# A change to a kernel

A Trainium2 kernel in raw Bass for eight cores. Each change is traced through the code before it is run; then its result is given, and at the end why.

## The inputs

From the reference program:

~~~python
D_MODEL = 1024
BATCH = 8
SEQ = 4096
DEPTH = 1
DEC_BATCH = 128
DEC_SEQ = 8
PAST_LEN = 16384
PAGE_SIZE = 128
MIX_WIDTH = D_MODEL
HG_WIDTH = MIX_WIDTH // 2
HG_EXPAND = 128
HG_HEADS = HG_WIDTH // HG_EXPAND
HG_DK = HG_EXPAND
HG_DV = HG_WIDTH // HG_HEADS
HG_CHUNK = 32
SWA_WIDTH = MIX_WIDTH - HG_WIDTH
SWA_HEAD_DIM = 64
SWA_Q_HEADS = SWA_WIDTH // SWA_HEAD_DIM
SWA_KV_HEADS = 2
SWA_GROUP = SWA_Q_HEADS // SWA_KV_HEADS
WINDOW = 128
SWA_SCALE = SWA_HEAD_DIM ** -0.5
D_FF = 4 * D_MODEL
EPS = 1e-6
IN_SPLITS = (HG_WIDTH, HG_WIDTH, HG_WIDTH, HG_WIDTH,
             SWA_Q_HEADS * SWA_HEAD_DIM, SWA_KV_HEADS * SWA_HEAD_DIM, SWA_KV_HEADS * SWA_HEAD_DIM)
N_IN = sum(IN_SPLITS)
kernel_name = 'hymba_hgrn2_swa_sink_decoder_step'
def setup_inputs(seed: int = 0) -> dict:
    key = jax.random.key(seed)
    ks = jax.random.split(key, 16)
    WB = min(WINDOW, PAST_LEN)
    nrm = jax.random.normal
    f32 = jnp.float32
    return {
        'x_prompt': nrm(ks[0], (BATCH, SEQ, D_MODEL), f32),
        'x_sample': nrm(ks[1], (DEC_BATCH, DEC_SEQ, D_MODEL), f32),
        'state_hgrn': 0.5 * nrm(ks[2], (DEPTH, DEC_BATCH, HG_HEADS, HG_DK, HG_DV), f32),
        'cache_swa_k': nrm(ks[3], (DEPTH, DEC_BATCH, WB, SWA_KV_HEADS, SWA_HEAD_DIM), f32),
        'cache_swa_v': nrm(ks[4], (DEPTH, DEC_BATCH, WB, SWA_KV_HEADS, SWA_HEAD_DIM), f32),
        'ln_mix': 1.0 + 0.02 * nrm(ks[5], (DEPTH, D_MODEL), f32),
        'w_in': nrm(ks[6], (DEPTH, D_MODEL, N_IN), f32) * D_MODEL ** -0.5,
        'lb_logits': 0.1 * nrm(ks[7], (DEPTH + 1, HG_HEADS * HG_DK), f32),
        'hg_norm': 1.0 + 0.02 * nrm(ks[8], (DEPTH, HG_DV), f32),
        'sinks': nrm(ks[9], (DEPTH, SWA_Q_HEADS), f32),
        'w_out': nrm(ks[10], (DEPTH, MIX_WIDTH, D_MODEL), f32) * MIX_WIDTH ** -0.5,
        'ln_mlp': 1.0 + 0.02 * nrm(ks[11], (DEPTH, D_MODEL), f32),
        'w_up': nrm(ks[12], (DEPTH, D_MODEL, D_FF), f32) * D_MODEL ** -0.5,
        'w_down': nrm(ks[13], (DEPTH, D_FF, D_MODEL), f32) * D_FF ** -0.5,
        'ln_final': 1.0 + 0.02 * nrm(ks[14], (D_MODEL,), f32),
    }
~~~

## The kernel

This version passes the check below. Parts that the changes do not touch are left out, as marked.

~~~python
import os
import numpy as np
import concourse.bass as bass
import concourse.mybir as mybir
from concourse.bass_utils import run_bass_kernel_spmd
F32 = mybir.dt.float32
BF16 = mybir.dt.bfloat16
AF = mybir.ActivationFunctionType
ALU = mybir.AluOpType
NCORES = 8
D = 1024
NT = 32
G = 4
NG = NT // G
NSLOT = 5
NCH = 24
EPS = 1e-6
W_DENSE = 0.25
W_ATT = 1.6
W_OUT = 0.6
W_WAIT = 3.0
W_SEQ = 1.2
PACE = 1.04
LEAD = 5
RIDE = 3
class Buf:
    __slots__ = ("ap", "w", "r", "al")
    def __init__(self, ap):
        self.ap = ap
        self.w = None
        self.r = {}
        self.al = ()
    def __getitem__(self, k):
        return self.ap[k]
class Eng:
    def __init__(self, h, semname):
        self.h = h
        self.semname = semname
        self.n = 0
        self.waited = {}
class Prog:
    def __init__(self, nc):
        self.nc = nc
        self.sems = {}
        self.dcnt = {}
        self.E = {}
        for name, h in (("pe", nc.tensor), ("act", nc.scalar), ("dve", nc.vector),
                        ("pool", nc.gpsimd), ("sp", nc.sync)):
            self.sems["e_" + name] = nc.alloc_semaphore("e_" + name)
            self.E[name] = Eng(h, "e_" + name)
    def dsem(self, name):
        if name not in self.sems:
            self.sems[name] = self.nc.alloc_semaphore(name)
            self.dcnt[name] = 0
        return name
    def _wait(self, e, tok):
        if tok is None:
            return
        sn, v = tok
        if e is self.E["pe"] and sn == "e_pe":
            return
        if e.waited.get(sn, 0) >= v:
            return
        e.h.wait_ge(self.sems[sn], v)
        e.waited[sn] = v
    def _deps(self, e, reads, writes):
        for b in reads:
            self._wait(e, b.w)
        for b in writes:
            self._wait(e, b.w)
            for sn, v in b.r.items():
                self._wait(e, (sn, v))
            for o in b.al:
                self._wait(e, o.w)
                for sn, v in o.r.items():
                    self._wait(e, (sn, v))
    @staticmethod
    def _mark(tok, reads, writes):
        sn, v = tok
        for b in reads:
            if b.r.get(sn, 0) < v:
                b.r[sn] = v
        for b in writes:
            b.w = tok
            b.r = {}
    def op(self, en, fns, reads=(), writes=()):
# ... lines 87 to 94 left out
        e.n += 1
        tok = (e.semname, e.n)
        self._mark(tok, reads, writes)
        return tok
    def dma(self, out, in_, reads=(), writes=(), sem=None, q="sp"):
        e = self.E[q]
        sem = sem + "_" + q
        self.dsem(sem)
        self._deps(e, reads, writes)
        ins = e.h.dma_start(out=out, in_=in_)
        ins.then_inc(self.sems[sem], 16)
        self.dcnt[sem] += 16
        tok = (sem, self.dcnt[sem])
        self._mark(tok, reads, writes)
        return tok
    def wait_engines(self, waiters, targets):
        for wn in waiters:
            e = self.E[wn]
            for tn in targets:
                t = self.E[tn]
                if t.n > 0:
                    self._wait(e, (t.semname, t.n))
class Carver:
    def __init__(self, pool_ap, nbytes, off=0):
        self.pool = pool_ap
        self.nbytes = nbytes
        self.off = off
        self.spans = []
    def take(self, free_shape, dt, parts=None):
# ... lines 124 to 126 left out
        assert self.off + nb <= self.nbytes, ("carve overflow", self.off, nb, self.nbytes)
        ap = self.pool[:, s:s + nb // 2]
        if dt == F32:
            ap = ap.bitcast(F32)
        if len(free_shape) > 1:
            names = "abcd"[:len(free_shape)]
            ap = ap.rearrange("p (%s) -> p %s" % (" ".join(names), " ".join(names)),
                              **{k: int(v) for k, v in zip(names, free_shape)})
        bufs = [Buf(ap)] if parts is None else [Buf(a) for a in parts(ap)]
        for b in bufs:
            self.spans.append((self.off, self.off + nb, b))
        self.off += (nb + 31) // 32 * 32
        return bufs[0] if parts is None else (bufs, ap)
def share(one, two):
    for a0, a1, a in one.spans:
        for b0, b1, b in two.spans:
            if a0 < b1 and b0 < a1:
                a.al = a.al + (b,)
                b.al = b.al + (a,)
class NS:
    pass
def build_program(worder=None, weights=None):
    record = worder is None
    wsum = {}
    WORDER = [] if record else list(worder)
    nc = bass.Bass("TRN2", target_bir_lowering=False, dynamic_dma_scratch_size=4096)
    P = Prog(nc)
    def din(name, shape, dt=F32):
        return nc.dram_tensor(name, list(shape), dt, kind="ExternalInput").ap()
    def dout(name, shape, dt=F32):
        return nc.dram_tensor(name, list(shape), dt, kind="ExternalOutput").ap()
    x_d = din("x", [NT * 128, D])
    xs_d = din("xs", [128, D])
    st_d = din("st", [16, 4, 128, 128])
    ck_d = din("ck", [16, 128, 128])
    cv_d = din("cv", [16, 128, 128])
    wall_d = din("wall", [NCH, 128, 4096])
# ... lines 164 to 178 left out
    wbf_d = nc.dram_tensor("wbf", [NCH, 128, 4096], BF16).ap()
    final_toks = []
    def wait_final():
        mx = {}
        for sn_, v_ in final_toks:
            mx[sn_] = max(mx.get(sn_, 0), v_)
        for sn_, v_ in mx.items():
            P._wait(P.E["sp"], (sn_, v_))
    def sb(name, free_shape, dt):
        return Buf(nc.alloc_sbuf_tensor("s_" + name, [128] + list(free_shape), dt)[:])
    C = NS()
# ... lines 190 to 213 left out
    NXS = 8
    XR = nc.alloc_sbuf_tensor("XR", [128, NXS * 2048], BF16)
# ... lines 216 to 219 left out
    NST = 8
    stat = [(sb("ssq%d" % i, [1], F32), sb("tv%d" % i, [1], F32), sb("rs%d" % i, [1], F32)) for i in range(NST)]
    class Cols:
        __slots__ = ("ap", "t")
        def __init__(self, ap, cut):
            self.ap = ap
            n = int(ap.shape[2])
            if cut == "cols":
                self.t = [Buf(ap[:, :, j * 128:(j + 1) * 128]) for j in range(n // 128)]
            else:
                self.t = [Buf(ap[:, k, :]) for k in range(8)]
        def __getitem__(self, k):
            return self.ap[k]
    xnT = Cols(sb("xnT", [8, 512], BF16).ap, "cols")
    hnTs = [Cols(sb("hnT%d" % i, [8, 512], BF16).ap, "cols") for i in range(2)]
    NKV = 8
# ... lines 236 to 239 left out
    Sall = nc.alloc_sbuf_tensor("Sst", [128, 512], F32)
    SB = Buf(Sall[:, :])
    S_bf = sb("S_bf", [512], BF16)
    omT = Cols(sb("omT", [8, 512], BF16).ap, "cols")
    aT = Cols(sb("aT", [8, 512], BF16).ap, "rows")
    wring = [sb("wr%d" % i, [8, 512], BF16) for i in range(NSLOT)]
    rl_p = [sb("rl%d" % i, [512], BF16) for i in range(2)]
    MBYTES = 30 * 1024 + 256
    M = nc.alloc_sbuf_tensor("M", [128, MBYTES // 2], BF16)
    UBYTES = 37 * 1024
    U = nc.alloc_sbuf_tensor("U", [128, UBYTES // 2], BF16)
    banks = [Buf(nc.alloc_psum_tensor("pb%d" % i, [128, 512], F32)[:]) for i in range(8)]
    pfreeq = list(range(8))
    def psum():
        assert pfreeq, "out of PSUM banks"
        return banks[pfreeq.pop(0)]
    def pfree(b):
        for i, bb in enumerate(banks):
            if bb is b:
                assert i not in pfreeq
                pfreeq.append(i)
                return
        raise AssertionError("not a bank")
    def pool1(fn, writes, reads=()):
        return P.op("pool", fn, reads=reads, writes=writes)
    cl = [(C.lbl, lbl_d), (C.hgn, hgn_d), (C.sinkT, sinkT_d), (C.esinkB, sinkB_d)]
    def const_loads():
        for b, d_ in cl:
            P.dma(b.ap, d_, writes=[b], sem="cst", q="act")
        ctok = ("cst_act", P.dcnt["cst_act"])
        for b, _ in cl:
            b.w = ctok
    def const_ops():
        pool1(lambda e: e.memset(C.ident[:, :], 0.0), [C.ident])
        pool1(lambda e: e.affine_select(out=C.ident[:, :], in_=C.ident[:, :], pattern=[[-1, 128]], base=0,
                                        channel_multiplier=1, compare_op=ALU.not_equal, fill=1.0), [C.ident])
        pool1(lambda e: e.memset(C.onesm[:, :], 1.0 / 128.0), [C.onesm])
        pool1(lambda e: e.memset(C.ones64[:, :], 1.0), [C.ones64])
        pool1(lambda e: e.memset(C.mhalf[:, :], -0.5), [C.mhalf])
        pool1(lambda e: e.memset(C.epsc[:, :], EPS), [C.epsc])
    def const_masks():
        pool1(lambda e: e.memset(C.smask[:, :], 1.0), [C.smask])
        pool1(lambda e: e.memset(C.smask[:, :].rearrange("p (c t) -> p c t", t=128)[:, :, 0:1], 0.0), [C.smask])
        pool1(lambda e: e.memset(C.swm_cur[:, :], 1.0), [C.swm_cur])
        pool1(lambda e: e.affine_select(out=C.swm_cur[:, :], in_=C.swm_cur[:, :], pattern=[[0, 4], [1, 128]], base=0,
                                        channel_multiplier=-1, compare_op=ALU.is_ge, fill=0.0), [C.swm_cur])
        pool1(lambda e: e.memset(C.swm_prev[:, :], 1.0), [C.swm_prev])
        pool1(lambda e: e.affine_select(out=C.swm_prev[:, :], in_=C.swm_prev[:, :], pattern=[[0, 4], [-1, 128]], base=-1,
                                        channel_multiplier=1, compare_op=ALU.is_ge, fill=0.0), [C.swm_prev])
        pool1(lambda e: e.memset(C.seqmask[:, :], 1.0), [C.seqmask])
        pool1(lambda e: e.affine_select(out=C.seqmask[:, :], in_=C.seqmask[:, :], pattern=[[-8, 16]], base=0,
                                        channel_multiplier=1, compare_op=ALU.is_ge, fill=0.0), [C.seqmask])
        pool1(lambda e: e.affine_select(out=C.seqmask[:, :], in_=C.seqmask[:, :], pattern=[[8, 16]], base=7,
                                        channel_multiplier=-1, compare_op=ALU.is_ge, fill=0.0), [C.seqmask])
        pool1(lambda e: e.memset(vS_all[:, :, :], 1.0), vS_t)
        pool1(lambda e: e.memset(Sall[:, :], 0.0), [SB])
        pool1(lambda e: e.memset(S_bf[:, :], 0.0), [S_bf])
    def const_gates():
# ... lines 298 to 301 left out
             reads=[C.lbl], writes=[C.dl])
        P.op("act", lambda e: e.activation(out=C.lb[:, :], in_=C.dl[:, :], func=AF.Sigmoid), reads=[C.dl], writes=[C.lb])
        P.op("dve", lambda e: e.tensor_scalar(out=C.oml[:, :], in0=C.lb[:, :], scalar1=-1.0, scalar2=1.0, op0=ALU.mult,
                                              op1=ALU.add), reads=[C.lb], writes=[C.oml])
        P.op("dve", lambda e: e.tensor_scalar(out=C.noml[:, :], in0=C.lb[:, :], scalar1=-1.0, scalar2=None, op0=ALU.add),
             reads=[C.lb], writes=[C.noml])
        P.op("dve", lambda e: e.tensor_scalar(out=C.homl[:, :], in0=C.oml[:, :], scalar1=0.5, scalar2=None, op0=ALU.mult),
             reads=[C.oml], writes=[C.homl])
        P.op("dve", lambda e: e.tensor_scalar(out=C.nhoml[:, :], in0=C.oml[:, :], scalar1=-0.5, scalar2=None, op0=ALU.mult),
             reads=[C.oml], writes=[C.nhoml])
        P.op("dve", lambda e: e.tensor_tensor(out=C.bfm[:, :], in0=C.lb[:, :], in1=C.homl[:, :], op=ALU.add),
             reads=[C.lb, C.homl], writes=[C.bfm])
    wslot_free = list(range(NSLOT))
    loaded = {}
    wr = {"next": 0, "use": 0}
    converted = set()
    wbfb = [Buf(None) for _ in range(NCH)]
    stores = []
    straight = []
    casts = []
    hold_back = []
    qc = {"conv": False}
    def store(one):
        cid, s_ = one[0], one[1]
        P.dma(wbf_d[cid], wring[s_].ap.rearrange("p a b -> p (a b)"), reads=[wring[s_]], writes=[wbfb[cid]],
              sem="ws%d" % s_)
    def flush_stores():
        while stores:
            store(stores.pop(0))
    def w_load(l):
        cid = WORDER[l]
        for t_ in [t_ for t_ in stores if wslot_free[0] == t_[1] or t_[0] == cid]:
            stores.remove(t_)
            store(t_)
        s_ = wslot_free.pop(0)
        loaded[l] = s_
        dst = wring[s_].ap.rearrange("p a b -> p (a b)")
        if cid in converted:
            P.dma(dst, wbf_d[cid], reads=[wbfb[cid]], writes=[wring[s_]], sem="wr%d" % s_)
        else:
            converted.add(cid)
            e = P.E["pool"]
            for tok in [hold_back.pop(0)] if hold_back else casts[-2:-1]:
                P._wait(e, tok)
            casts.append(P.dma(dst, wall_d[cid], writes=[wring[s_]], sem="wc%d" % s_, q="pool"))
            stores.append([cid, s_, 10])
    def convert():
        for cid in WORDER[wr["next"]:]:
            if cid not in converted:
                converted.add(cid)
                e = P.E["pool"]
                P._wait(e, ("e_pe", P.E["pe"].n))
                if len(straight) > 1:
                    P._wait(e, straight[-2])
                straight.append(P.dma(wbf_d[cid], wall_d[cid], writes=[wbfb[cid]], sem="cd%d" % (len(straight) % 2),
                                      q="pool"))
                return
    def w_prefetch(most=NCH):
        if record:
            return
        while wslot_free and wr["next"] < len(WORDER) and most > 0:
            w_load(wr["next"])
            wr["next"] += 1
            most -= 1
    tk = {"i": 0, "every": 3}
    def tick():
        tk["i"] += 1
        for t_ in stores:
            t_[2] -= 1
        if stores and stores[0][2] <= 0 and tk["i"] % 3 == 0:
            P._wait(P.E["sp"], ("e_pe", P.E["pe"].n))
            store(stores.pop(0))
        w_prefetch()
        if qc["conv"] and not record and tk["i"] % tk["every"] == 0:
            convert()
    def w_use(cid):
        u = wr["use"]
        wr["use"] += 1
        if record:
            WORDER.append(cid)
        else:
            assert WORDER[u] == cid, (u, cid, WORDER[u])
        if u not in loaded:
            assert wr["next"] == u
            w_load(u)
            wr["next"] += 1
        w_prefetch()
        return wring[loaded[u]], u
    def w_release(u):
        wslot_free.append(loaded.pop(u))
        w_prefetch()
    def carve():
        one = Carver(U[:, :], UBYTES)
        two = Carver(U[:, :], UBYTES)
        K = NS()
# ... lines 397 to 417 left out
        B = NS()
        B.TB = 512
        B.sample = False
        B.qtT = cvr.take([4, 512], BF16)
        B.ktT = cvr.take([4, 512], BF16)
# ... lines 423 to 429 left out
        T = NS()
        T.TB = 128
        T.sample = True
        B.sg4 = K.sg4
        B.G = K
        T.G = K
# ... lines 436 to 438 left out
        A = NS()
        A.TB = 512
        A.sample = False
        A.qtT = alt.take([4, 512], BF16)
        A.ktT = alt.take([4, 512], BF16)
# ... lines 444 to 449 left out
        A.G = NS()
        A.kt = K.kt_tok
        def over(cols, n):
            cv = Carver(cols.ap.rearrange("p a b -> p (a b)"), 8192)
            bufs = [cv.take([512], F32) for _ in range(n)]
            for b_ in bufs:
                b_.al = tuple(cols.t)
            for c_ in cols.t:
                c_.al = c_.al + tuple(bufs)
            return bufs
        A.sg4 = over(aT, 4)
        A.G.gt, A.G.kf, A.G.bt, A.G.Enb = over(xnT, 4)
# ... lines 462 to 481 left out
        T.xs = Buf(M[:, 0:2048].bitcast(F32))
        T.ckb.al = tuple(T.S0[0:2]) + (T.xs,)
        T.xs.al = tuple(T.S0[0:2]) + (T.ckb,)
# ... lines 485 to 497 left out
    def norm_stats(src, scrap):
        ssq, tv, rs = stat[stc["i"] % NST]
        stc["i"] += 1
        P.op("act", lambda e: e.activation(out=scrap[:, :], in_=src[:, :], func=AF.Square, accum_out=ssq[:, 0:1]),
             reads=[src], writes=[ssq, scrap])
        P.op("act", lambda e: e.activation(out=tv[:, :], in_=ssq[:, :], func=AF.Ln, scale=1.0 / D, bias=C.epsc[:, 0:1]),
             reads=[ssq, C.epsc], writes=[tv])
        P.op("act", lambda e: e.activation(out=rs[:, :], in_=tv[:, :], func=AF.Exp, scale=-0.5), reads=[tv], writes=[rs])
        return rs
    def norm_pre(src, gain):
        assert xnb_free, "xnb ring exhausted"
        xb = xnb[xnb_free.pop(0)]
        rs = norm_stats(src, xb)
        P.op("dve", lambda e: e.scalar_tensor_tensor(out=xb[:, :], in0=src[:, :], scalar=rs[:, 0:1], in1=gain[:, :],
                                                     op0=ALU.mult, op1=ALU.mult), reads=[src, rs, gain], writes=[xb])
        return xb
    def norm_post(xb, dstT, j):
        bk = psum()
        bkb = bk.ap.bitcast(BF16)
        P.op("pe", [lambda e, k=k: e.transpose(bkb[:, k * 128:(k + 1) * 128], xb[:, k * 128:(k + 1) * 128], C.ident[:, :])
                    for k in range(8)], reads=[xb, C.ident], writes=[bk])
        P.op("dve", lambda e: e.tensor_copy(out=dstT[:, 0:8, j * 128:(j + 1) * 128],
                                            in_=bkb.rearrange("p (a b) -> p a b", a=8)), reads=[bk], writes=[dstT.t[j]])
        pfree(bk)
        for i_, b_ in enumerate(xnb):
            if b_ is xb:
                xnb_free.append(i_)
    def fm_mm(W, col0, srcT, TB, ncols=128):
        bk = psum()
        P.op("pe", [lambda e, k=k: e.matmul(bk[0:ncols, 0:TB], lhsT=W[:, k, col0:col0 + ncols], rhs=srcT[:, k, 0:TB],
                                            start=(k == 0), stop=(k == 7)) for k in range(8)],
             reads=[W] + srcT.t[0:TB // 128], writes=[bk])
        return bk
    def tm_mm(W, ncols, srcT, j, c0=0):
        bk = psum()
        P.op("pe", [lambda e, k=k: e.matmul(bk[:, 0:ncols], lhsT=srcT[:, k, j * 128:(j + 1) * 128], rhs=W[:, k, c0:c0 + ncols],
                                            start=(k == 0), stop=(k == 7)) for k in range(8)],
             reads=[W, srcT.t[j]], writes=[bk])
        return bk
    def xt_load(n):
        i_ = stc["x"] % 2
        stc["x"] += 1
        src = xs_d if n < 0 else x_d[n * 128:(n + 1) * 128, :]
        P.dma(xt[i_].ap, src, writes=[xt[i_]], sem="xt%d" % i_, q="pool" if n < 0 or n >= 3 * G else "sp")
        return xt[i_]
    def xnorm_steps(B, src, nxt):
        for j in range(B.TB // 128):
            xb = norm_pre(src(j), C.gmix)
            yield W_WAIT
            norm_post(xb, B.xnT, j)
            nxt(j)
            yield W_OUT
    def head_steps(parts, order="fqgsvk", take=w_use, give=w_release, beside=None):
        todo = [part for h in range(4) for B, _, _ in parts for part in gate(B, h)]
        past = set()
        def half_gate():
            if todo and "f" in past and "q" in past:
                todo.pop(0)()
        def proj_f(W, B, h):
            bk = fm_mm(W, h * 128, B.xnT, B.TB)
            dst = B.sg4[h]
            P.op("act", lambda e: e.activation(out=dst[:, 0:B.TB], in_=bk[:, 0:B.TB], func=AF.Tanh, scale=0.5), reads=[bk],
                 writes=[dst])
            pfree(bk)
        def proj_s(W, B, h, dst):
            bk = fm_mm(W, h * 128, B.xnT, B.TB)
            P.op("act", lambda e: e.activation(out=dst[:, h, :], in_=bk[:, 0:B.TB], func=AF.Silu), reads=[bk], writes=[dst])
            pfree(bk)
        def proj_l(W, B, g):
            bk = fm_mm(W, g * 128, B.xnT, B.TB)
            P.op("dve", lambda e: e.tensor_copy(out=B.qsT[:, g, :], in_=bk[:, 0:B.TB]), reads=[bk], writes=[B.qsT])
            pfree(bk)
        def proj_v(W, B, j):
            bk = tm_mm(W, 512, B.xnT, j)
            P.op("act", lambda e: e.copy(out=B.v_tok[:, j, :], in_=bk[:, :]), reads=[bk], writes=[B.v_tok])
            pfree(bk)
        def proj_k(W, B, tiles):
            TB = B.TB
            bk = fm_mm(W, 0, B.xnT, TB)
            s0_ = kv_slot(tiles[0])
            P.op("act", lambda e: e.copy(out=kT_all[:, s0_ * 128:s0_ * 128 + TB], in_=bk[:, 0:TB]), reads=[bk],
                 writes=kT_t[s0_:s0_ + TB // 128])
            pfree(bk)
        def proj_kv(W, B, j, n):
            ns = kv_slot(n)
            if n < NT - 1:
                bk = tm_mm(W, 128, B.xnT, j, 128)
                P.op("dve", lambda e: e.tensor_copy(out=vS_t[ns].ap, in_=bk[:, 0:128].rearrange("p (a b) -> p a b", a=2)),
                     reads=[bk], writes=[vS_t[ns]])
            else:
                bk = tm_mm(W, 256, B.xnT, j)
                both = K.sg4[0]
                P.op("act", lambda e: e.copy(out=both[:, 0:256], in_=bk[:, 0:256]), reads=[bk], writes=[both])
                P.op("dve", lambda e: e.tensor_copy(out=vS_t[ns].ap, in_=both[:, 128:256].rearrange("p (a b) -> p a b", a=2)),
                     reads=[both], writes=[vS_t[ns]])
                kd, vd = (ks_d[:, 120:128, :], vs_d[:, 120:128, :]) if B.sample else (kp_d, vp_d)
                final_toks.append(P.dma(kd, both[:, 0:128], reads=[both], sem="kvo"))
                final_toks.append(P.dma(vd, both[:, 128:256], reads=[both], sem="kvo"))
            pfree(bk)
        cids = {"q": 0, "g": 1, "f": 2, "s": 3, "v": 4, "k": 5}
        for sec in order:
            cid = cids[sec]
            W, u = take(cid)
            if sec in "fqgs":
                for h in range(4):
                    for B, _, _ in parts:
                        if sec == "f":
                            proj_f(W, B, h)
                        elif sec == "s":
                            proj_l(W, B, h)
                            half_gate()
                        else:
                            proj_s(W, B, h, B.qtT if sec == "q" else B.sgT)
                        if beside is not None and sec == "s":
                            next(beside, None)
                        yield W_DENSE * B.TB / 512
            elif sec == "v":
                for B, tiles, _ in parts:
                    for j, n in enumerate(tiles):
                        proj_v(W, B, j)
                        half_gate()
                        if beside is not None:
                            next(beside, None)
                        yield W_DENSE
            else:
                for B, tiles, _ in parts:
                    proj_k(W, B, tiles)
                    half_gate()
                    yield W_DENSE
                    for j, n in enumerate(tiles):
                        proj_kv(W, B, j, n)
                        half_gate()
                        yield W_DENSE / 2
            past.add(sec)
            give(u)
        while todo:
            half_gate()
    def kv_slot(n):
        return NKV if n == NT else n % NKV
    def gate(B, h):
        TB = B.TB
        nt = TB // 128
        sg = B.sg4[h]
        gt, kf, bt, Enb = B.G.gt, B.G.kf, B.G.bt, B.G.Enb
        def open_():
            P.op("act", lambda e: e.activation(out=gt[:, 0:TB], in_=sg[:, 0:TB], func=AF.Ln, scale=C.homl[:, h:h + 1],
                                               bias=C.bfm[:, h:h + 1]), reads=[sg, C.homl, C.bfm], writes=[gt])
            P.op("dve", lambda e: e.tensor_scalar(out=kf[:, 0:TB], in0=sg[:, 0:TB], scalar1=C.nhoml[:, h:h + 1],
                                                  scalar2=C.homl[:, h:h + 1], op0=ALU.mult, op1=ALU.add),
                 reads=[sg, C.nhoml, C.homl], writes=[kf])
            P.op("dve", lambda e: e.tensor_tensor_scan(out=bt[:, 0:TB], data0=B.smask[:, 0:TB], data1=gt[:, 0:TB], initial=0.0,
                                                       op0=ALU.mult, op1=ALU.add), reads=[B.smask, gt], writes=[bt])
        def close_():
            P.op("act", lambda e: e.activation(out=Enb[:, 0:TB], in_=bt[:, 0:TB], func=AF.Exp, scale=-1.0), reads=[bt],
                 writes=[Enb])
            P.op("act", lambda e: e.activation(out=bt[:, 0:TB], in_=bt[:, 0:TB], func=AF.Exp), reads=[Enb], writes=[bt])
            P.op("dve", lambda e: e.tensor_tensor(out=B.ktT[:, h, :], in0=kf[:, 0:TB], in1=Enb[:, 0:TB], op=ALU.mult),
                 reads=[kf, Enb], writes=[B.ktT])
            P.op("dve", lambda e: e.tensor_tensor(out=B.qtT[:, h, :], in0=B.qtT[:, h, :], in1=bt[:, 0:TB], op=ALU.mult),
                 reads=[bt], writes=[B.qtT])
            nd, step, last = (16, 8, 7) if B.sample else (nt, 128, 127)
            P.op("act", lambda e: e.copy(out=B.dec[:, h * nd:(h + 1) * nd],
                                         in_=bt[:, 0:TB].rearrange("p (s i) -> p s i", i=step)[:, :, last]),
                 reads=[bt], writes=[B.dec])
        return open_, close_
    def hg_front(B, j):
        cs = slice(j * 128, (j + 1) * 128)
        bkA = psum()
        P.op("pe", [lambda e, h=h: e.matmul(bkA[:, h * 128:(h + 1) * 128], lhsT=B.ktT[:, h, cs], rhs=B.qtT[:, h, cs],
                                            start=True, stop=True) for h in range(4)],
             reads=[B.ktT, B.qtT], writes=[bkA])
        if B.sample:
# ... lines 670 to 683 left out
    def hg_square(bkO):
        P.op("act", lambda e: e.activation(out=K.sqn[:, :], in_=bkO[:, :], func=AF.Square), reads=[bkO], writes=[K.sqn])
    def hg_norm_out(B, j, bkO):
        cs = slice(j * 128, (j + 1) * 128)
        bkM = psum()
        P.op("pe", lambda e: e.matmul(bkM[:, :], lhsT=C.onesm[:, :], rhs=K.sqn[:, :], start=True, stop=True),
             reads=[C.onesm, K.sqn], writes=[bkM])
        P.op("act", lambda e: e.activation(out=K.lnv[:, :], in_=bkM[:, :], func=AF.Ln, bias=C.epsc[:, 0:1]),
# ... lines 692 to 701 left out
    def state_step(st_ap, bufs, bkP, B, nd, i):
        dcb = B.dec[:, :].rearrange("p (h n) -> p h n", h=4)[:, :, i:i + 1] if B.sample else \
            B.dec[:, 0:4 * nd].rearrange("p (h n) -> p h n", h=4)[:, :, i:i + 1]
        dcb = dcb.to_broadcast([128, 4, 128])
        P.op("dve", lambda e: e.tensor_tensor(out=K.St[:, :], in0=bkP[:, :], in1=st_ap, op=ALU.add), reads=[bkP] + bufs,
             writes=[K.St])
        pfree(bkP)
        P.op("dve", lambda e: e.tensor_tensor(out=st_ap.rearrange("p (h v) -> p h v", h=4),
                                              in0=K.St[:, :].rearrange("p (h v) -> p h v", h=4), in1=dcb, op=ALU.mult),
             reads=[K.St, B.dec], writes=bufs)
    def hg_state(B, j):
# ... lines 713 to 716 left out
        for h in range(4):
            hs = slice(h * 128, (h + 1) * 128)
            fns.append(lambda e, h=h, hs=hs: e.matmul(bkO[:, hs], lhsT=B.v_tok[:, j, hs], rhs=K.ATm[:, hs], start=True,
                                                      stop=False))
            fns.append(lambda e, h=h, hs=hs: e.matmul(bkO[:, hs], lhsT=S_bf[:, hs], rhs=B.qtT[:, h, cs], start=False,
                                                      stop=True))
        P.op("pe", fns, reads=[B.v_tok, K.ATm, S_bf, B.qtT], writes=[bkO])
        bkP = psum()
        P.op("pe", [lambda e, hs=slice(h * 128, (h + 1) * 128): e.matmul(bkP[:, hs], lhsT=B.kt[:, hs],
                                                                         rhs=B.v_tok[:, j, hs], start=True, stop=True)
                    for h in range(4)], reads=[B.kt, B.v_tok], writes=[bkP])
        hg_square(bkO)
# ... lines 729 to 745 left out
    def swa_pv(kv, pts):
        bk = psum()
        fns = []
        for g in range(4):
            for i, (ks, pt) in enumerate(pts):
                fns.append(lambda e, g=g, i=i, ks=ks, pt=pt: e.matmul(
                    bk[:, g * 65:(g + 1) * 65], lhsT=pt[:, g * 128:(g + 1) * 128], rhs=vS_all[:, ks, kv * 65:(kv + 1) * 65],
                    start=(i == 0), stop=(i == len(pts) - 1)))
        P.op("pe", fns, reads=[pt for _, pt in pts] + [vS_t[ks] for ks, _ in pts], writes=[bk])
        return bk
# ... lines 756 to 769 left out
    def swa_out(B, j):
        cs = slice(j * 128, (j + 1) * 128)
        bk = psum()
        bkb = bk.ap.bitcast(BF16)
        P.op("pe", [lambda e, g=g: e.transpose(bkb[:, g * 128:(g + 1) * 128], K.oS[:, g * 128:(g + 1) * 128], C.ident[:, :])
                    for g in range(4)], reads=[K.oS, C.ident], writes=[bk])
        P.op("act", lambda e: e.copy(out=B.omT[:, 4:8, cs], in_=bkb[:, 0:512].rearrange("p (a b) -> p a b", a=4)),
             reads=[bk], writes=[B.omT.t[j]])
        pfree(bk)
    ptc = {"i": 0}
    def swa_st(B, rows, ks, qrhs, mask):
        bkS = psum()
        P.op("pe", lambda e: e.matmul(bkS[:, :], lhsT=kT_all[rows, ks * 128:(ks + 1) * 128], rhs=qrhs, start=True,
# ... lines 783 to 810 left out
    def attention_items(B, tiles):
        hgO, cur, prv, bks = {}, {}, {}, {}
        def cs(j):
            return slice(j * 128, (j + 1) * 128)
        def front(j):
            hg_front(B, j)
        def state(j):
            hgO[j] = hg_state(B, j)
        def score(j):
            cur[j] = swa_pair(B, kv_slot(tiles[j]), cs(j), C.swm_cur)
        def score_prev(j):
            prv[j] = swa_pair(B, kv_slot(tiles[j] - 1), cs(j), C.swm_prev)
        def gnorm(j):
            hg_norm_out(B, j, hgO.pop(j))
        def pv(j):
            bks[j] = [swa_pv(kv, [cur[j][kv]] + ([prv[j][kv]] if j in prv else [])) for kv in range(2)]
        def snorm(j):
            swa_norm(bks.pop(j))
        def sout(j):
            swa_out(B, j)
# ... lines 831 to 835 left out
        return [(f.__name__, k, f) for f, k in order if k <= last and (f is not score_prev or tiles[k] > 0)]
    def back_steps(parts, xn, tails, ready=lambda: True):
        pend = []
        def post():
            if pend:
                xb0, hn0, j0 = pend.pop(0)
                norm_post(xb0, hn0, j0)
        def out_tile(B, slot, hn, j):
            if not hold:
                hold.extend([w_use(6), w_use(7)])
            for nh in range(2):
                out_mm(B, hold[nh][0], nh, j, slot)
                yield W_OUT
            pend.append((norm_pre(slot, C.gmlp), hn, j))
        def pull(gen):
            w = next(gen, None)
            return [] if w is None else [w]
# ... lines 853 to 905 left out
    def out_mm(B, W, nh, j, xs_):
        bk = psum()
        P.op("pe", [lambda e, k=k: e.matmul(bk[:, :], lhsT=B.omT[:, k, j * 128:(j + 1) * 128], rhs=W[:, k, :],
                                            start=(k == 0), stop=(k == 7)) for k in range(8)],
             reads=[B.omT.t[j], W], writes=[bk])
        P.op("dve", lambda e: e.tensor_tensor(out=xs_[:, nh * 512:(nh + 1) * 512], in0=bk[:, :],
                                              in1=xs_[:, nh * 512:(nh + 1) * 512], op=ALU.add), reads=[bk], writes=[xs_])
        pfree(bk)
    def sample_masks(T):
        pool1(lambda e: e.memset(T.smask[:, :], 1.0), [T.smask])
        pool1(lambda e: e.memset(T.smask[:, :].rearrange("p (c t) -> p c t", t=8)[:, :, 0:1], 0.0), [T.smask])
        pool1(lambda e: e.memset(T.cmask[:, :], 1.0), [T.cmask])
        for pat, cm in (([[8, 16], [1, 8]], -1), ([[-8, 16], [0, 8]], 1)):
            pool1(lambda e, pat=pat, cm=cm: e.affine_select(out=T.cmask[:, :], in_=T.cmask[:, :], pattern=pat, base=0,
                                                            channel_multiplier=cm, compare_op=ALU.is_ge, fill=0.0),
                  [T.cmask])
        pool1(lambda e: e.memset(T.swm_c[:, :], 1.0), [T.swm_c])
        pool1(lambda e: e.affine_select(out=T.swm_c[:, :], in_=T.swm_c[:, :], pattern=[[-1, 8]], base=-1,
                                        channel_multiplier=1, compare_op=ALU.is_ge, fill=0.0), [T.swm_c])
    def cache_load(T):
        for dst, src, sem in ((T.ckb, ck_d, "sck"), (T.cvb, cv_d, "scv")):
            for c4 in range(4):
                P.dma(dst.ap[:, c4 * 4:(c4 + 1) * 4, :], src[c4 * 4:(c4 + 1) * 4].rearrange("s k c -> k s c"),
                      writes=[dst] if c4 == 0 else [], sem=sem, q="pool")
            dst.w = (sem + "_pool", P.dcnt[sem + "_pool"])
    def sample_caches(T):
        for c4 in range(4):
            bk = psum()
            bkb = bk.ap.bitcast(BF16)
            P.op("pe", [lambda e, i=i: e.transpose(bkb[:, i * 128:(i + 1) * 128], T.ckb[:, c4 * 4 + i, :], C.ident[:, :])
                        for i in range(4)], reads=[T.ckb, C.ident], writes=[bk])
            P.op("act", lambda e, bkb=bkb, c4=c4: e.copy(out=T.kcT[:, c4 * 4:(c4 + 1) * 4, :],
                                                         in_=bkb[:, 0:512].rearrange("p (a b) -> p a b", a=4)), reads=[bk],
                 writes=[T.kcT])
            pfree(bk)
            yield W_SEQ
    def sample_attention(T):
        TS = kv_slot(NT)
        st = NS()
        def front():
            hg_front(T, 0)
            st.bkO = psum()
            P.op("pe", [lambda e, h=h: e.matmul(st.bkO[:, h * 128:(h + 1) * 128], lhsT=T.v_tok[:, 0, h * 128:(h + 1) * 128],
                                                rhs=K.ATm[:, h * 128:(h + 1) * 128], start=(h == 0), stop=False,
                                                skip_group_check=True) for h in range(4)],
                 reads=[T.v_tok, K.ATm], writes=[st.bkO])
        def load(seq):
            s0 = T.S0[seq % 4]
            P.dma(s0.ap.rearrange("p (h v) -> p h v", h=4), st_d[seq].rearrange("h d v -> d h v"), writes=[s0],
                  sem="sc%d" % (seq % 4), q="act")
        def stage_a(seq):
            s0 = T.S0[seq % 4]
            s0b = T.S0b[seq % 2]
            ktm = T.ktm[seq % 2]
            P.op("act", lambda e: e.copy(out=s0b[:, :], in_=s0[:, :]), reads=[s0], writes=[s0b])
            P.op("dve", lambda e: e.tensor_scalar(out=ktm[:, :], in0=T.kt[:, :], scalar1=C.seqmask[:, seq:seq + 1],
                                                  scalar2=None, op0=ALU.mult), reads=[T.kt, C.seqmask], writes=[ktm])
# ... lines 963 to 975 left out
        def stage_b(seq, bkP):
            s0 = T.S0[seq % 4]
            state_step(s0[:, :], [s0], bkP, T, 16, seq)
            final_toks.append(P.dma(ss_d[seq].rearrange("h d v -> d h v"), s0.ap.rearrange("p (h v) -> p h v", h=4),
                                    reads=[s0], sem="sn%d" % (seq % 4), q="pool"))
            if 0 < seq < 13:
                load(seq + 3)
# ... lines 983 to 996 left out
        def norm():
            hg_square(st.bkO)
            hg_norm_out(T, 0, st.bkO)
# ... lines 1000 to 1030 left out
    def mlp_steps(parts):
        for q in range(4):
            for rr in range(2):
                W, u = w_use(8 + 2 * q + rr)
                for qq in range(4):
                    fl = rr * 4 + qq
                    for B, slots, hn, _ in parts:
                        TB = B.TB
# ... lines 1039 to 1074 left out
    def p8(xs_, yd):
        if not gf["loaded"]:
            gf["loaded"] = True
            P.dma(C.gfin.ap, gfin_d, writes=[C.gfin], sem="gfin", q="pool")
        i_ = xnb_free.pop(0)
        xnb_free.append(i_)
        rs = norm_stats(xs_, xnb[i_])
        P.op("dve", lambda e: e.scalar_tensor_tensor(out=xs_[:, :], in0=xs_[:, :], scalar=rs[:, 0:1], in1=C.gfin[:, :],
                                                     op0=ALU.mult, op1=ALU.mult), reads=[rs, C.gfin], writes=[xs_])
        i_ = [k for k, b in enumerate(xres) if b is xs_]
        final_toks.append(P.dma(yd, xs_.ap, reads=[xs_], sem="yx%d" % (i_[0] if i_ else NXS), q="pool"))
    def interleave(key, genA, genB, lead, early=0.0, pace=PACE):
        done = {"a": 0.0, "b": 0.0}
        total = (weights or {}).get(key, {"a": 7.0, "b": 60.0} if key == "p" else {"a": 1.0, "b": 1.0})
        ok = {"a": True, "b": True}
        def step(which, gen):
            w = next(gen, None)
            tick()
            if w is None:
                ok[which] = False
            else:
                done[which] += w
        for _ in range(lead):
            step("a", genA)
        a0 = done["a"]
        while ok["a"] or ok["b"]:
            fa = (done["a"] - a0) / max(1e-6, total["a"] - a0 - early)
            fb = done["b"] / max(1e-6, total["b"])
            if ok["b"] and (fb <= fa * pace or not ok["a"]):
                step("b", genB)
            else:
                step("a", genA)
        wsum[key] = done
    def chain(*gens):
        for g_ in gens:
            for w in g_:
                yield w
    K, B, T, A = carve()
    def load_x(n):
        b_ = xres[n % NXS]
        P.dma(b_.ap, x_d[n * 128:(n + 1) * 128, :], writes=[b_], sem="x%d" % (n % NXS), q="pool" if n >= 3 * G else "sp")
        return b_
    def main_schedule():
        xs = {}
        def gtiles(g):
            return list(range(g * G, (g + 1) * G))
        def head(g):
            BB = A if g == 1 else B
            parts = [(BB, gtiles(g), None)]
            if g == RIDE:
                parts.append((T, [NT], None))
                cache_load(T)
            return head_steps(parts)
        xq = []
        xahead = list(range(2 * G, (RIDE + 1) * G)) + [-1] + list(range((RIDE + 1) * G, NT))
        def xnorms(g):
            t0 = g * G
            if g == RIDE:
                sample_masks(T)
            def nxt(j):
                if xahead:
                    xq.append(xt_load(xahead.pop(0)))
            gen = xnorm_steps(B, lambda j: xq.pop(0), nxt)
            return chain(gen, xnorm_steps(T, lambda j: xq.pop(0), nxt)) if g == RIDE else gen
        def back(g, xn, tails, ready=lambda: True):
            BB = A if g == 1 else B
            parts = [(BB, gtiles(g), xs[g], hnTs[(g + 1) % 2])]
            if g == RIDE:
                parts.append((T, [NT], [T.xs], T.hnT))
            return back_steps(parts, xn, tails, ready)
        def second(g):
            if g + 1 >= NG:
                return
            xn = xnorms(g + 2) if g + 2 < NG else iter(())
            tails = []
            for w in back(g + 1, xn, tails):
                yield w
            if g + 2 < NG:
                for _ in xn:
                    yield W_WAIT
                for k, w in enumerate(head(g + 2)):
                    yield w
                    if k >= 1:
                        w = next(tails[0], None)
                        if w is not None:
                            yield W_OUT
            for w in tails[0]:
                yield w
        def second_norms():
            q_ = [norm_pre(xs[1][0], C.gmix), norm_pre(xs[1][1], C.gmix)]
            yield W_OUT
            for j in range(G):
                norm_post(q_.pop(0), A.xnT, j)
                if j + 2 < G:
                    q_.append(norm_pre(xs[1][j + 2], C.gmix))
                yield W_OUT
        def start_tail(tails):
            yield W_WAIT
            for w in tails[0]:
                yield w
        xs[0] = [load_x(n) for n in gtiles(0)]
        P.op("pool", lambda e: e.memset(stat[0][1][:, :], 1.0), writes=[stat[0][1]])
        P.op("act", lambda e: e.activation(out=stat[0][0][:, :], in_=stat[0][1][:, :], func=AF.Square), reads=[stat[0][1]],
             writes=[stat[0][0]])
        P.dma(C.gmix.ap, gmix_d, writes=[C.gmix], sem="gmix", q="act")
        const_loads()
        hold_back.extend([xs[0][0].w, xs[0][G - 1].w])
        const_ops()
        w_prefetch(1)
        const_masks()
        w_prefetch(1)
        if casts:
            w_prefetch(1)
            P._wait(P.E["sp"], casts[2])
        xs[1] = [load_x(n) for n in gtiles(1)]
        w_prefetch()
        xbs = []
        for j in range(G):
            xbs.append(norm_pre(xs[0][j], C.gmix))
            if j > 0:
                norm_post(xbs.pop(0), xnT, j - 1)
        norm_post(xbs.pop(0), xnT, G - 1)
        const_gates()
        P.dma(C.gmlp.ap, gmlp_d, writes=[C.gmlp], sem="gmlp", q="act")
        held = {}
        def hold_on(cid):
            held[cid] = w_use(cid)
            return held[cid]
        def keep(u):
            if 2 in held and held[2][1] == u:
                w_release(held.pop(2)[1])
        norms1 = second_norms()
        for _ in head_steps([(B, gtiles(0), None)], take=hold_on, give=keep, beside=norms1):
            tick()
        for _ in norms1:
            tick()
        qc["conv"] = True
        tk["every"] = 16
        tails = []
        given = []
        def give_up(u):
            w_release(u)
            given.append(u)
        interleave("p", head_steps([(A, gtiles(1), None)], order="qgsfvk",
                                   take=lambda cid: held.pop(cid) if cid in held else w_use(cid), give=give_up),
                   chain(back(0, iter(()), tails, lambda: len(given) >= 3), start_tail(tails)), 4, pace=1.4)
        qc["conv"] = False
        xq.extend([xt_load(xahead.pop(0)), xt_load(xahead.pop(0))])
        for g in range(NG):
            if g + 2 < NG:
                xs[g + 2] = [None] * G
            if g == RIDE + 1:
                final_toks.append(P.dma(ks_d[:, 0:120, :], ck_d[:, 8:128, :], sem="kvc"))
                final_toks.append(P.dma(vs_d[:, 0:120, :], cv_d[:, 8:128, :], sem="kvc"))
            parts = [(B, xs[g], hnTs[(g + 1) % 2], y_d[g * G * 128:(g + 1) * G * 128, :])]
            if g == RIDE:
                parts.append((T, [T.xs], T.hnT, ys_d))
            interleave(g, mlp_steps(parts), second(g), LEAD if g + 1 < NG else 0,
                       5.0 if g + 2 >= NG else 0.0)
    main_schedule()
    wait_final()
    P.wait_engines(["sp"], ["act", "dve", "pool", "pe"])
    return nc, WORDER, wsum
def _chunk_k(a):
    return np.ascontiguousarray(a.reshape(8, 128, 512).transpose(1, 0, 2)).reshape(128, 4096)
def _build_wall(w_in, w_out, w_up, w_down):
    zq, zf, zi, zg = w_in[:, 0:512], w_in[:, 512:1024], w_in[:, 1024:1536], w_in[:, 1536:2048]
    sq, sk, sv = w_in[:, 2048:2560], w_in[:, 2560:2688], w_in[:, 2688:2816]
    sqP = np.concatenate([np.concatenate([sq[:, g * 64:(g + 1) * 64], sq[:, (4 + g) * 64:(5 + g) * 64]], axis=1)
# ... lines 1244 to 1254 left out
def _make_in_maps(x_prompt, x_sample, state_hgrn, cache_swa_k, cache_swa_v, ln_mix, w_in, lb_logits, hg_norm, sinks,
# ... lines 1256 to 1269 left out
    for c in range(NCORES):
        in_maps.append({
            "x": x_prompt[c],
            "xs": np.ascontiguousarray(x_sample[16 * c:16 * (c + 1)].reshape(128, D)),
            "st": state_hgrn[0, 16 * c:16 * (c + 1)],
            "ck": np.ascontiguousarray(cache_swa_k[0, 16 * c:16 * (c + 1)].reshape(16, 128, 128)),
# ... lines 1276 to 1279 left out
def kernel(x_prompt, x_sample, state_hgrn, cache_swa_k, cache_swa_v, ln_mix, w_in, lb_logits, hg_norm, sinks,
# ... lines 1281 to 1287 left out
    R = res.results
    y_prompt = np.stack([R[c]["y"] for c in range(NCORES)], axis=0).reshape(8, 4096, D)
    y_sample = np.concatenate([R[c]["ys"].reshape(16, 8, D) for c in range(NCORES)], axis=0)
    sp = np.stack([R[c]["sp"] for c in range(NCORES)], axis=0)[None]
    kp = np.stack([R[c]["kp"].reshape(128, 2, 64) for c in range(NCORES)], axis=0)[None]
    vp = np.stack([R[c]["vp"].reshape(128, 2, 64) for c in range(NCORES)], axis=0)[None]
    ss = np.concatenate([R[c]["ss"] for c in range(NCORES)], axis=0)[None]
    ks = np.concatenate([R[c]["ks"].reshape(16, 128, 2, 64) for c in range(NCORES)], axis=0)[None]
    vs = np.concatenate([R[c]["vs"].reshape(16, 128, 2, 64) for c in range(NCORES)], axis=0)[None]
    out = (y_prompt, y_sample, sp, kp, vp, ss, ks, vs)
    return tuple(np.ascontiguousarray(o, dtype=np.float32) for o in out)
~~~

## The check

Each version is built for the chip and then run in the instruction-level simulator with its race detector on. The run must end, and the outputs must be finite and agree with the reference within bounds. A version can fail by a data race, a semaphore race, a deadlock, NaN or inf, wrong values, a read of memory that it has not written, or a refusal by the build. The simulator fills memory that was never written with NaN and refuses most reads of bytes that still belong to an earlier tile.

## Change 1, to the kernel above

~~~diff
--- before.py
+++ after.py
@@ -320,11 +320,11 @@
     straight = []
     casts = []
     hold_back = []
-    qc = {"conv": False}
+    once = []
+    qc = {"conv": False, "thin": False}
     def store(one):
         cid, s_ = one[0], one[1]
-        P.dma(wbf_d[cid], wring[s_].ap.rearrange("p a b -> p (a b)"), reads=[wring[s_]], writes=[wbfb[cid]],
-              sem="ws%d" % s_)
+        P.dma(rows(wbf_d, cid), flat(wring[s_], cid), reads=[wring[s_]], writes=[wbfb[cid]], sem="ws%d" % s_)
     def flush_stores():
         while stores:
             store(stores.pop(0))
@@ -335,16 +335,29 @@
             store(t_)
         s_ = wslot_free.pop(0)
         loaded[l] = s_
-        dst = wring[s_].ap.rearrange("p a b -> p (a b)")
         if cid in converted:
-            P.dma(dst, wbf_d[cid], reads=[wbfb[cid]], writes=[wring[s_]], sem="wr%d" % s_)
-        else:
-            converted.add(cid)
-            e = P.E["pool"]
+            P.dma(flat(wring[s_], cid), rows(wbf_d, cid), reads=[wbfb[cid]], writes=[wring[s_]], sem="wr%d" % s_)
+            return
+        e = P.E["pool"]
+        for half in range(2):
             for tok in [hold_back.pop(0)] if hold_back else casts[-2:-1]:
                 P._wait(e, tok)
-            casts.append(P.dma(dst, wall_d[cid], writes=[wring[s_]], sem="wc%d" % s_, q="pool"))
-            stores.append([cid, s_, 10])
+            casts.append(P.dma(flat(wring[s_], cid, half), rows(wall_d, cid, half), writes=[wring[s_]] if half == 0 else [],
+                               sem="wc%d" % s_, q="pool"))
+        wring[s_].w = casts[-1]
+        if qc["thin"] and cid not in once and len(once) % 2 == 0:
+            once.append(cid)
+            return
+        once.append(cid)
+        converted.add(cid)
+        stores.append([cid, s_, 10])
+    def cut(ap, cid, half):
+        v = ap[:, 0:8, 0:256] if cid == 5 else ap
+        return v if half is None else v[:, 4 * half:4 * half + 4, :]
+    def flat(buf, cid, half=None):
+        return cut(buf.ap, cid, half)
+    def rows(dram, cid, half=None):
+        return cut(dram[cid].rearrange("p (a b) -> p a b", a=8), cid, half)
     def convert():
         for cid in WORDER[wr["next"]:]:
             if cid not in converted:
@@ -608,16 +621,12 @@
                             half_gate()
                         else:
                             proj_s(W, B, h, B.qtT if sec == "q" else B.sgT)
-                        if beside is not None and sec == "s":
-                            next(beside, None)
                         yield W_DENSE * B.TB / 512
             elif sec == "v":
                 for B, tiles, _ in parts:
                     for j, n in enumerate(tiles):
                         proj_v(W, B, j)
                         half_gate()
-                        if beside is not None:
-                            next(beside, None)
                         yield W_DENSE
             else:
                 for B, tiles, _ in parts:
@@ -627,6 +636,8 @@
                     for j, n in enumerate(tiles):
                         proj_kv(W, B, j, n)
                         half_gate()
+                        if beside is not None:
+                            next(beside, None)
                         yield W_DENSE / 2
             past.add(sec)
             give(u)
@@ -1178,16 +1189,15 @@
              writes=[stat[0][0]])
         P.dma(C.gmix.ap, gmix_d, writes=[C.gmix], sem="gmix", q="act")
         const_loads()
-        hold_back.extend([xs[0][0].w, xs[0][G - 1].w])
+        hold_back.extend([xs[0][G - 2].w, xs[0][G - 1].w])
         const_ops()
         w_prefetch(1)
         const_masks()
         w_prefetch(1)
         if casts:
-            w_prefetch(1)
-            P._wait(P.E["sp"], casts[2])
+            w_prefetch()
+            P._wait(P.E["sp"], casts[8])
         xs[1] = [load_x(n) for n in gtiles(1)]
-        w_prefetch()
         xbs = []
         for j in range(G):
             xbs.append(norm_pre(xs[0][j], C.gmix))
@@ -1209,7 +1219,7 @@
         for _ in norms1:
             tick()
         qc["conv"] = True
-        tk["every"] = 16
+        tk["every"] = 9
         tails = []
         given = []
         def give_up(u):
@@ -1217,8 +1227,9 @@
             given.append(u)
         interleave("p", head_steps([(A, gtiles(1), None)], order="qgsfvk",
                                    take=lambda cid: held.pop(cid) if cid in held else w_use(cid), give=give_up),
-                   chain(back(0, iter(()), tails, lambda: len(given) >= 3), start_tail(tails)), 4, pace=1.4)
+                   chain(back(0, iter(()), tails, lambda: len(given) >= 3), start_tail(tails)), 0, pace=1.25)
         qc["conv"] = False
+        qc["thin"] = True
         xq.extend([xt_load(xahead.pop(0)), xt_load(xahead.pop(0))])
         for g in range(NG):
             if g + 2 < NG:
~~~

### Trace

1. The hunks, in order.
 - Hunk 1: `qc` gains `"thin"` and a list `once` is added. `store` now moves `flat(wring[s_], cid)` to `rows(wbf_d, cid)` on `ws%d`.
 - Hunk 2: `w_load` sends two half casts on the pool queue, both with `sem="wc%d" % s_`. Only half 0 declares a write, and `wring[s_].w = casts[-1]` follows. `cut`, `flat` and `rows` narrow chunk 5 to columns 0:256. The thin branch skips the store and the `converted` mark.
 - Hunks 3 and 4: `beside` moves from the s and v sections to the k section.
 - Hunk 5: `hold_back` starts with `xs[0][2].w`. All five slots are prefetched before the sp wait, which is now on `casts[8]`.
 - Hunks 6 and 7: `every` becomes 9, lead 0, pace 1.25, and `thin` is set after the "p" interleave.

2. Shapes. `wring[s].ap` is [128,8,512], and `dram[cid].rearrange("p (a b) -> p a b", a=8)` is the same. Half 0 takes rows 0:4 and half 1 takes rows 4:8. For chunk 5 each half is [128,4,256]. The casts go F32 to BF16 from `q="pool"`, and the Trainium skill allows a cast during DMA only from GpSimd. The plain loads and stores on sp are BF16 to BF16. Every operand is legal and both sides match.

3. Does anything read chunk 5 past column 255? `proj_k` calls `fm_mm(W, 0, ...)`, columns 0:128. `proj_kv` calls `tm_mm(W, 128, ..., 128)`, columns 128:256, or `tm_mm(W, 256, ...)`, columns 0:256. The store reads 0:256 and the later reload reads 0:256 of `wbf_d[5]`. A `convert` of chunk 5 writes the whole row. No unwritten byte is read.

4. Is half 1 ordered after the slot's earlier users? It has `writes=[]`, so `_deps` emits nothing for it. Half 0 has already put the waits for `wring[s_].w`, its readers and `ws` on the pool sequencer, and those waits stand before half 1 on the same stream. Half 1 is issued only after them. The PE then waits on `wring[s_].w = casts[-1]`, for example ("wc0_pool", 32). 32 is the full count of both transfers, so the matmuls see both halves. The data side closes.

5. The throttle waits, by hand. `hold_back` has two tokens.
 - Load 0, slot 0: half 0 pops `xs[0][2].w` and issues with token (wc0_pool, 16). Half 1 pops `xs[0][3].w` and issues with (wc0_pool, 32). Nothing between them waits for wc0, so both are in flight on wc0_pool.
 - Load 1, slot 1, half 0: `hold_back` is empty, so `casts[-2:-1]` is `[casts[0]]` = (wc0_pool, 16). `P._wait(e, tok)` emits `wait_ge(wc0_pool, 16)`.
 - Load 1, half 1: `casts` has 3 entries, so `casts[-2]` is `casts[1]` = (wc0_pool, 32), a full count.
 - Load 2, half 0: `casts[-2]` is `casts[2]` = (wc1_pool, 16), with `casts[3]` already issued on wc1_pool.
 So every half 0 after load 0 waits for an intermediate value, except where `waited` already covers it.

6. Can `wait_ge(wc0_pool, 16)` be met by something other than half 0? A pool DMA posts +1 from each of 16 engines, and those finish independently. The Trainium skill, in "DMA: Bandwidth & Descriptors", states that with two DMAs in flight on one semaphore a wait for the first's count can pass on the second's early completions. Here eight +1 from half 0 and eight from half 1 give 16. Does an earlier wait rule this out? The one between the two issues names an x load's semaphore, not wc0. The question stays open as a fault: the wait has no single meeting set of increments.

7. Before the change, `casts[-2:-1]` named another slot's semaphore with one DMA per load. The slot's next cast waited for the previous one through `wring[s_].w` or its readers. `convert` alternates `cd0`/`cd1` and waits for `straight[-2]`, so each of its semaphores has one transfer in flight. `const_loads` and `cache_load` do put several DMAs on one semaphore, but their tokens are replaced by the final count. The new code waits at an intermediate one.

8. The sp wait. The two `w_prefetch(1)` calls give `casts[0..3]`, and `w_prefetch()` fills the three remaining slots, `casts[4..9]`. Index 8 exists and is slot 4's half 0, (wc4_pool, 16). `casts[9]` goes out on wc4_pool with only a wait for `casts[7]` between. So sp's `wait_ge(wc4_pool, 16)` has the same ambiguity, now across engines. In the record pass `w_prefetch` returns at once and `casts` is empty, so the index is not touched.

9. Does an early pass of those waits damage data? They only pace casts and x loads. `load_x` for tiles 4..7 targets other `xres` slots, and each cast waits for its own slot. Values stay right. The damage is to the semaphore's meaning, which a check on semaphores judges apart from the values.

10. Deadlock at start-up: the casts wait on sp's `xs[0]` loads, which are issued before sp's wait. Five loads use five distinct slots, so no store is needed. No cycle.

11. Thin branch: a chunk seen first with `len(once)` even is left out of `converted` and recast later. On the second load `cid not in once` is false, so it is marked and stored. A reload from `wbf_d` needs `cid in converted`, hence a queued store (flushed by the `t_[0] == cid` test) or a `convert`. Closed.

12. `beside` now advances four times in the k section. `second_norms` yields five times and `for _ in norms1` drains the rest. It holds two `xnb` entries at most at a time. The placement of `A.xnT` is in `carve`, partly left out.

13. Lead 0: the first step goes to b, since 0 <= 0. Five held slots (q, g, s, v, k) leave none free until q is given. `w_use(6)` is behind `ready`, whose use in `back_steps` is left out. Nothing printed shows it bypassed.

14. Weighing: the data order closes in step 4, chunk 5 in step 3, start-up in step 10. What stays is the intermediate wait of steps 5, 6 and 8. It is in the program on every schedule and is first met at the second weight load, before any output exists. Whether the detector also treats two transfers of one pool queue as unordered is the remaining doubt, though the skill says nothing orders DMAs across the engines. The forecast is a semaphore race on wc0_pool at value 16.

Verdict before the run: it fails with a semaphore race (chance of passing: 25 in 100).

### Result

The version failed with a semaphore race.

~~~text
SemaphoreRace: Pool (I-85) waits for semaphore $111 wc0_pool >= 16, which can be met by Pool (I-65) (incremented it to 16) and also by Pool (I-67) (incremented it to 32): on hardware the wait may pass after either.
~~~

## Trying a fix

Step 5 found this, and step 8 its twin: `casts[-2:-1]` gives load 1 the count 16 of `wc0_pool`, while I-67, half 1, can supply increments beside I-65. Both printed waits, the pacing one and `casts[8]`, need a slot's full count.

~~~diff
--- before.py
+++ after.py
@@ -341,5 +341,5 @@
         e = P.E["pool"]
         for half in range(2):
-            for tok in [hold_back.pop(0)] if hold_back else casts[-2:-1]:
+            for tok in [hold_back.pop(0)] if hold_back else casts[-1:] if half == 0 else []:
                 P._wait(e, tok)
             casts.append(P.dma(flat(wring[s_], cid, half), rows(wall_d, cid, half), writes=[wring[s_]] if half == 0 else [],
@@ -1197,5 +1197,5 @@
         if casts:
             w_prefetch()
-            P._wait(P.E["sp"], casts[8])
+            P._wait(P.E["sp"], casts[9])
         xs[1] = [load_x(n) for n in gtiles(1)]
         xbs = []
~~~

Before half 0, `casts[-1]` is the previous load's second half, so its count includes both halves; half 1 follows unpaced except on load 0, and at most two halves are in flight. `casts[9]` is slot 4's full count. A slot's next cast first waits for that count. All awaited casts are issued earlier, so no cycle appears. The remaining risk is a hidden fault in the reordered norms, lead 0 or left-out lines. Chance of passing: 82 in 100.

The patched version passed the check.

The run confirms that full counts satisfy the check. The message names the pacing wait; no run shows whether the check would also report the wait on `casts[8]`, since both edits were made together. The patched version was not run on a chip. The patch cures the fault, since both waits now name the last increment issued on their semaphore. It gives up the overlap of a load's first half with the previous load's second half, while the split, the thin branch and the full start-up prefetch stay.

## Why change 1 failed

The rule that decides the case comes from the message and the Trainium skill's DMA page: two transfers in flight on one semaphore mix the increments of their 16 engines, so only the full count is meaningful. The passing kernel had one cast per load and semaphore, and a slot's next cast waited for its previous one.

On a chip the wait could pass early. The printed code uses it only to pace casts and x loads, while weight readers wait for the full count. The data would therefore likely stay right, though timing would shift (not run).

The trace in hindsight. The forecast before the first run was right, and step 5 decided it. The result settles step 14's doubt: the detector does treat two transfers of one Pool queue as able to meet either count. Step 8's wait on `casts[8]` is a second case of the same fault, which the message does not name; the patched version waits for `casts[9]`, slot 4's full count, instead. Steps 12 and 13 lean on left-out parts of `carve` and `back_steps`, as they say. The patched version passed with both in place, so neither hid a further fault that this check finds.

To carry over. When one DMA is split into two on the same semaphore, check every saved token of the first part: a wait for its intermediate count is ambiguous while the second part may be in flight, even if the buffer's own token holds the full count.
